# A change to a kernel

A Trainium2 kernel in Tile. Each change is traced through the code before it is run; then its result is given, and at the end why.

## The inputs

From the reference program:

~~~python
D_MODEL = 1024
BATCH = 1
SEQ = 256
DEPTH = 4
GRID_W = 64
CTX_LEN = 256
N_MIXERS = 4
D_FF = 4 * D_MODEL
ALPHA = (2 * DEPTH) ** 0.25
BETA = (8 * DEPTH) ** -0.25
NORM_EPS = 1e-6
ROPE_BASE = 10000.0
QUERY_BLOCK = 128
CHUNK = 64
MLA_HEADS = D_MODEL // 64
MLA_NOPE = 64
MLA_ROPE = 32
MLA_V = 64
MLA_KV_LORA = 4 * MLA_V
MLA_Q_LORA = 3 * MLA_KV_LORA
DIFF_HEAD_DIM = 64
DIFF_HEADS = D_MODEL // (2 * DIFF_HEAD_DIM)
DIFF_WIDTH = DIFF_HEADS * 2 * DIFF_HEAD_DIM
GLA_HEADS = 4
GLA_KEY_DIM = D_MODEL // 2
GLA_VALUE_DIM = D_MODEL
GLA_DK = GLA_KEY_DIM // GLA_HEADS
GLA_DV = GLA_VALUE_DIM // GLA_HEADS
GLA_GATE_RANK = 16
GLA_GATE_NORM = 16.0
GLA_IN_WIDTH = 2 * GLA_KEY_DIM + 2 * GLA_VALUE_DIM + 2 * GLA_GATE_RANK
GDN_HEAD_DIM = 128
GDN_KEY_HEADS = D_MODEL // GDN_HEAD_DIM
GDN_VALUE_HEADS = 2 * GDN_KEY_HEADS
GDN_KEY_DIM = GDN_KEY_HEADS * GDN_HEAD_DIM
GDN_VALUE_DIM = GDN_VALUE_HEADS * GDN_HEAD_DIM
GDN_CONV = 5
N_A = (DEPTH + 3) // 4
N_B = (DEPTH + 2) // 4
~~~

The reference program's inputs, by name, type and shape:

~~~text
x: float32 [1, 256, 1024]
c: float32 [1, 1024]
ctx: float32 [1, 256, 1024]
c_ctx: float32 [1024]
ada_w: float32 [4, 1024, 6144]
ada_b: float32 [4, 6144]
ln1_g: float32 [4, 1024]
ln1_b: float32 [4, 1024]
ln2_g: float32 [4, 1024]
ln2_b: float32 [4, 1024]
mlp_w1: float32 [4, 1024, 4096]
mlp_w2: float32 [4, 4096, 1024]
mla_w_in: float32 [1, 1024, 1056]
mla_q_norm: float32 [1, 768]
mla_kv_norm: float32 [1, 256]
mla_w_qb: float32 [1, 768, 1536]
mla_w_kvb: float32 [1, 256, 2048]
mla_w_out: float32 [1, 1024, 1024]
diff_w_in: float32 [1, 1024, 3072]
diff_lambda_q1: float32 [1, 64]
diff_lambda_k1: float32 [1, 64]
diff_lambda_q2: float32 [1, 64]
diff_lambda_k2: float32 [1, 64]
diff_subln: float32 [1, 128]
diff_w_out: float32 [1, 1024, 1024]
gla_w_in: float32 [1, 1024, 3104]
gla_gate_w_fwd: float32 [1, 16, 512]
gla_gate_b_fwd: float32 [1, 512]
gla_gate_w_bwd: float32 [1, 16, 512]
gla_gate_b_bwd: float32 [1, 512]
gla_norm: float32 [1, 256]
gla_w_out: float32 [1, 1024, 1024]
gdn_w_in: float32 [1, 1024, 6208]
gdn_conv_w: float32 [1, 5, 4096]
gdn_a_log_fwd: float32 [1, 16]
gdn_dt_bias_fwd: float32 [1, 16]
gdn_a_log_bwd: float32 [1, 16]
gdn_dt_bias_bwd: float32 [1, 16]
gdn_norm: float32 [1, 128]
gdn_w_out: float32 [1, 2048, 1024]
~~~

## The kernel

This version passes the check below. Parts that the changes do not touch are left out, as marked.

~~~python
import math
from contextlib import ExitStack
import numpy as np
import concourse.bass as bass
import concourse.tile as tile
from concourse import mybir
from concourse._compat import with_exitstack
F32 = mybir.dt.float32
F32R = mybir.dt.float32r
U32 = mybir.dt.uint32
AF = mybir.ActivationFunctionType
ALU = mybir.AluOpType
AX = mybir.AxisListType
PSUM = bass.MemoryType.PSUM
D = 1024
S = 256
T2 = 512
DEPTH = 4
FF = 4096
ALPHA = (2 * DEPTH) ** 0.25
EPS = 1e-6
KT = D // 128
LAT = (0, S)
CTX = (S, T2)
class Cols:
    def __init__(self):
        self.at, self.n = {}, 0
    def add(self, name, n):
# ... lines 29 to 31 left out
for _n, _w in [("c", 8), ("c_ctx", 8), ("ada_b", 192), ("ln1_g", 32), ("ln1_b", 32), ("ln2_g", 32), ("ln2_b", 32),
               ("mla_q_norm", 6), ("mla_kv_norm", 2), ("diff_subln", 1), ("gla_norm", 2), ("gdn_norm", 1), ("gdn_conv", 160)]:
    COLS.add(_n, _w)
def _cols(v):
    return np.asarray(v).reshape(-1, 128).T
def _wa(w, kc=8):
    k, f = w.shape
    w = w.reshape(k // (128 * kc), kc, 128, f // 128, 128)
    return np.ascontiguousarray(w.transpose(3, 0, 2, 1, 4)).reshape(f // 128, k // (128 * kc), 128, kc * 128)
def _wb(w):
    k, f = w.shape
    w = w.reshape(k // 256, 2, 128, f // 512, 512)
    return np.ascontiguousarray(w.transpose(3, 0, 2, 1, 4)).reshape(f // 512, k // 256, 128, 1024)
def _rope(dim):
    n_freq = dim // 4
    f = np.float32(10000.0) ** (-np.arange(n_freq, dtype=np.float32) / np.float32(n_freq))
    tok = np.arange(S)
    ang = np.concatenate([np.outer(f, (tok // 64).astype(np.float32)), np.outer(f, (tok % 64).astype(np.float32))], 0)
    p = np.arange(128)
    ang = ang[(p % dim) // 2].astype(np.float32)
    sign = np.where(p % 2 == 0, -1.0, 1.0).astype(np.float32)[:, None]
    return [np.cos(ang), np.sin(ang) * sign]
def _layout(x):
    g = {k: np.asarray(v) for k, v in x.items()}
    g["gdn_conv"] = g["gdn_conv_w"][0]
    o = {}
    o["hT"] = np.concatenate([g["x"][0].T.reshape(KT, 128, S), g["ctx"][0].T.reshape(KT, 128, S)], 2)
    o["cols"] = np.concatenate([_cols(g[n]) for n in COLS.at], 1)
    a = g["ada_w"].reshape(DEPTH, KT, 128, 3, 2048)
    o["ada"] = a.transpose(0, 3, 1, 2, 4)
    o["w1"] = np.stack([_wa(g["mlp_w1"][i]) for i in range(DEPTH)])
    o["w2"] = np.stack([_wa(g["mlp_w2"][i]) for i in range(DEPTH)])
    w = g["mla_w_in"][0]
    o["mla_in"] = _wa(np.concatenate([w[:, 768:1024]] + [w[:, 1024:1056]] * 4 + [w[:, :768]], 1))
    w = g["mla_w_qb"][0].reshape(768, 16, 96)
    o["mla_qb"] = _wa(np.concatenate([w[:, :, :64].reshape(768, 1024), w[:, :, 64:].reshape(768, 512)], 1), 6)
# ... lines 68 to 72 left out
    o["diff_qk"] = np.stack([_wa(w[:, :1024])[:, 0], _wa(w[:, 1024:2048])[:, 0]], 1)
    o["diff_v"] = _wb(w[:, 2048:])
    o["diff_out"] = _wa(g["diff_w_out"][0])
    o["lam"] = np.stack([g["diff_lambda_q1"][0], g["diff_lambda_q2"][0], g["diff_lambda_k1"][0], g["diff_lambda_k2"][0]])
    w = g["gla_w_in"][0]
    o["gla_qk"] = np.stack([_wa(w[:, :512])[:, 0], _wa(w[:, 512:1024])[:, 0]], 1)
# ... lines 79 to 81 left out
    wg = np.zeros((33, 2, 512), np.float32)
    for e, d in enumerate(("fwd", "bwd")):
# ... lines 84 to 88 left out
    o["gdn_q"], o["gdn_k"], o["gdn_v"], o["gdn_z"] = (
# ... lines 90 to 92 left out
    o["gdn_out"] = w.transpose(0, 3, 2, 1, 4).reshape(4, 4, 128, 1024)
    gp = np.stack([np.stack([g[f"gdn_{n}_{d}"][0] for d in ("fwd", "bwd")]) for n in ("a_log", "dt_bias")])
    o["gdn_gate"] = np.concatenate([np.repeat(gp[None], 64, 0), np.repeat(gp[None, :, ::-1], 64, 0)], 0)
    t, c = np.arange(128)[:, None], np.arange(128)[None]
# ... lines 97 to 102 stand in the diff
    same = t // 64 == c // 64
    o["tri"] = np.stack([(t <= c) & same, (t > c) & same, (t >= c) & same, (t < c) & same, t <= c, t >= c],
                        1).astype(np.float32)
    o["rope"] = np.concatenate(_rope(32) + _rope(64), 1)
    o["swap"] = np.eye(128, dtype=np.float32)[np.arange(128) ^ 1]
    o["ident"] = np.eye(128, dtype=np.float32)
    return {k: np.ascontiguousarray(v) for k, v in o.items()}
class Trunk:
    def __init__(self, ctx, tc, ins, out, layers=(0, 1, 2, 3), mixers=(0, 1, 2, 3), last=DEPTH - 1):
        self.ctx, self.tc, self.nc, self.I, self.out = ctx, tc, tc.nc, ins, out
        self.layers, self.mixers, self.last = layers, mixers, last
        nc = self.nc
        pool = lambda name, bufs, **k: ctx.enter_context(tc.tile_pool(name=name, bufs=bufs, **k))
# ... lines 116 to 122 stand in the diff
        nc.scalar.preload_act_table_set("natural_log_exp_and_others")
        c = self.const
        self.cols = c.tile([128, COLS.n], F32, name="cols")
        nc.sync.dma_start(self.cols, ins["cols"])
# ... lines 127 to 130 left out
        self.epsc = c.tile([128, 1], F32, name="epsc")
        nc.vector.memset(self.epsc, EPS)
        self.one = c.tile([128, 1], F32, name="one")
        nc.vector.memset(self.one, 1.0)
        self.z = self.big.tile([128, KT, T2], F32, name="z")
    def open_u(self, pool, t=T2):
        p = pool("u", 1)
        self.uh = p.tile([128, KT, t], F32R, name="uh")
        self.ul = p.tile([128, KT, t], F32R, name="ul")
    def col(self, name, i=0, n=None):
        a, w = COLS.at[name]
        n = w if n is None else n
        return self.cols[:, a + i:a + i + n]
    def weights(self, src, width=1024):
# ... lines 145 to 149 left out
        nc.scalar.copy(hi[:, :width], raw[:, :width])
# ... lines 151 to 155 left out
        mm(ps, lhsT=ah, rhs=bl, start=start, stop=False)
        mm(ps, lhsT=ah, rhs=bh, start=False, stop=False)
        mm(ps, lhsT=al, rhs=bh, start=False, stop=stop)
    def proj(self, blocks, n=T2, t0=0, kc=8, x=None, outer=False):
        xh, xl = x or (self.uh, self.ul)
        sl = slice(t0, t0 + n)
        if outer:
# ... lines 163 to 168 left out
            yield from pss
            return
        for b in blocks:
# ... lines 172 to 176 left out
            yield ps
    def silu_small(self, out, x, w):
        nc = self.nc
        e = self.tmp.tile([128, w], F32, name="se")
        nc.scalar.activation(e, x, AF.Exp, scale=-1.0)
# ... lines 182 to 184 left out
    def ada_prepare(self):
# ... lines 186 to 188 left out
        self.sT = self.first.tile([128, KT, 32], F32, name="sT")
        nc.vector.memset(self.sT, 0.0)
        self.silu_small(self.sT[:, :, 0], self.col("c"), KT)
        self.silu_small(self.sT[:, :, 1], self.col("c_ctx"), KT)
    def ada(self, i):
        nc = self.nc
        mods = self.const.tile([128, 48, 2], F32, name=f"mods{i % 2}")
        for grp in range(3):
            ps = self.ax.tile([128, 512], F32, name="ax")
            for k in range(KT):
                ws = []
                for half in range(2):
                    w = self.adap.tile([128, 1024], F32, name="adaw")
                    nc.sync.dma_start(w, self.I["ada"][i, grp, k, :, 1024 * half:1024 * half + 1024])
                    ws.append(w)
                for b in range(4):
                    nc.tensor.matmul(ps[32 * b:32 * b + 32, :], lhsT=self.sT[:, k, :],
                                     rhs=ws[b // 2][:, 512 * (b % 2):512 * (b % 2) + 512], start=k == 0, stop=k == KT - 1)
            y = self.tmp.tile([128, 512], F32, name="t512")
            nc.scalar.copy(y, ps)
            tr = self.ax.tile([128, 512], F32, name="ax")
# ... lines 210 to 212 left out
            for r in range(2):
                nc.vector.tensor_tensor(mods[:, 16 * grp:16 * grp + 16, r].rearrange("p (g s) -> p g s", g=4),
                                        v[:, :, :, r],
                                        self.col("ada_b", 48 * i + 16 * grp, 16).rearrange("p (g s) -> p g s", g=4),
                                        op=ALU.add)
        self.mods = getattr(self, "mods", {})
        self.mods[i] = mods
    def coef(self, i, sub, r):
# ... lines 221 to 224 left out
        a = self.const.tile([128, 8], F32, name=f"cA{sub}{r}")
        b = self.const.tile([128, 8], F32, name=f"cB{sub}{r}")
# ... lines 227 to 229 left out
        else:
            gn, bn, j = ("ln1_g", "ln1_b", i) if sub else ("ln2_g", "ln2_b", i - 1)
            g, be = self.col(gn, 8 * j, 8), self.col(bn, 8 * j, 8)
            nc.vector.scalar_tensor_tensor(a, sc, 1.0, g, op0=ALU.add, op1=ALU.mult)
            nc.vector.scalar_tensor_tensor(b, sc, 1.0, be, op0=ALU.add, op1=ALU.mult)
# ... lines 235 to 237 left out
    def alpha(self, i, sub):
        nc = self.nc
        gn, bn, j = ("ln1_g", "ln1_b", i) if sub else ("ln2_g", "ln2_b", i - 1)
        g = self.const.tile([128, 8], F32, name=f"aG{sub}")
        b = self.const.tile([128, 8], F32, name=f"aB{sub}")
        nc.vector.tensor_scalar_mul(g, self.col(gn, 8 * j, 8), -0.5 * ALPHA)
        nc.vector.tensor_scalar_mul(b, self.col(bn, 8 * j, 8), ALPHA)
        return g, b
    def ln_add(self, d, t):
# ... lines 247 to 254 left out
        if d == 3:
            cp = self.st.tile([128, T2], F32, name="st")
# ... lines 257 to 261 left out
        for e in range(0 if d == 3 else d, d + 1):
            nc.vector.tensor_sub(z[:, e, :t], z[:, e, :t], self.cs[:, :t])
            sq = self.s2 if e == 0 else self.tmp.tile([128, T2], F32, name="t512")
            nc.scalar.square(sq[:, :t], z[:, e, :t])
# ... lines 266 to 268 left out
            nc.vector.tensor_add(self.s2[:, :t], self.s2[:, :t], sq[:, :t])
    def ln_finish(self, t):
        nc = self.nc
        m = self.st.tile([128, T2], F32, name="st")
        nc.tensor.matmul(m[:, :t], lhsT=self.ones, rhs=self.s1[:, :t], start=True, stop=True)
        q = self.st.tile([128, T2], F32, name="st")
        nc.tensor.matmul(q[:, :t], lhsT=self.ones, rhs=self.s2[:, :t], start=True, stop=True)
        mean = self.big.tile([128, T2], F32, name="mean")
        nc.scalar.mul(mean[:, :t], m[:, :t], 1.0 / D)
        v = self.tmp.tile([128, T2], F32, name="t512")
        nc.vector.tensor_mul(v[:, :t], mean[:, :t], mean[:, :t])
        nc.vector.scalar_tensor_tensor(v[:, :t], q[:, :t], 1.0 / D, v[:, :t], op0=ALU.mult, op1=ALU.subtract)
        rstd = self.big.tile([128, T2], F32, name="rstd")
        self.rsqrt(rstd[:, :t], v[:, :t])
# ... lines 283 to 291 stand in the diff
    def normed(self, d, t, mean, rstd):
        nc = self.nc
        n = self.tmp.tile([128, T2], F32, name="t512")
        nc.vector.tensor_sub(n[:, :t], self.z[:, d, :t], mean[:, :t])
        nc.vector.tensor_mul(n[:, :t], n[:, :t], rstd[:, :t])
        return n
    def enter(self, i, sub, t, stats):
        nc = self.nc
        streams = [LAT, CTX][:1 if t == S else 2]
        co = [self.coef(i, sub, r) for r in range(len(streams))]
# ... lines 302 to 304 left out
        for d in range(KT):
            if first:
                n = self.z[:, d, :]
            else:
                n = self.normed(d, t, *stats)
            u = self.tmp.tile([128, T2], F32, name="t512")
            for (a, b), (ca, cb, _) in zip(streams, co):
                nc.vector.tensor_scalar(u[:, a:b], n[:, a:b], ca[:, d:d + 1], cb[:, d:d + 1], op0=ALU.mult, op1=ALU.add)
            nc.scalar.copy(self.uh[:, d, :t], u[:, :t])
# ... lines 314 to 316 left out
            else:
                nc.scalar.activation(self.z[:, d, :t], n[:, :t], AF.Identity, scale=ag[:, d:d + 1], bias=ab[:, d:d + 1])
        self.gates = [g for _, _, g in co]
    def residual(self, d, ps, t):
        nc = self.nc
        for (a, b), g in zip([LAT, CTX][:1 if t == S else 2], self.gates):
            nc.vector.scalar_tensor_tensor(self.z[:, d, a:b], ps[:, a:b], g[:, d:d + 1], self.z[:, d, a:b],
                                           op0=ALU.mult, op1=ALU.add)
    def mlp(self, i, t):
        nc = self.nc
        with self.tc.tile_pool(name=f"hid{i}", bufs=1) as hp:
            for blk in range(4):
                hh = hp.tile([128, 8, T2], F32R, name="hh")
                hl = hp.tile([128, 8, T2], F32R, name="hl")
                for g in range(2):
                    blocks = [self.I["w1"][i, blk * 8 + g * 4 + j, 0] for j in range(4)]
                    for j, ps in enumerate(self.proj(blocks, n=t, outer=blk == 0 and g == 0)):
                        f = g * 4 + j
                        r = self.tmp.tile([128, T2], F32, name="t512")
                        nc.scalar.activation(r[:, :t], ps[:, :t], AF.Relu)
                        nc.vector.tensor_mul(r[:, :t], r[:, :t], r[:, :t])
                        nc.scalar.copy(hh[:, f, :t], r[:, :t])
                        nc.vector.tensor_sub(hl[:, f, :t], r[:, :t], hh[:, f, :t].bitcast(F32))
                for d in range(KT):
# ... lines 341 to 348 left out
    def split(self, hi, lo, x):
        self.nc.scalar.copy(hi, x)
        self.nc.vector.tensor_sub(lo, x, hi.bitcast(F32))
    def rsqrt_sum(self, out, s, n, t):
        nc = self.nc
        ps = self.st.tile([128, T2], F32, name="st")
        nc.tensor.matmul(ps[:, :t], lhsT=self.ones, rhs=s, start=True, stop=True)
        nc.scalar.mul(s, ps[:, :t], 1.0 / n)
        self.rsqrt(out, s)
    def rope(self, x, swapped, tab, out):
        nc = self.nc
        ps = self.ax.tile([128, T2], F32, name="ax")
# ... lines 361 to 365 left out
    def softmax(self, p, ps, n, scale):
# ... lines 367 to 369 left out
        nc.vector.tensor_scalar_mul(m[:, 1:2], m[:, 0:1], -scale)
        nc.scalar.activation(p[:, :n], ps[:, :n], AF.Exp, scale=scale, bias=m[:, 1:2], accum_out=m[:, 2:3])
        nc.vector.reciprocal(m[:, 3:4], m[:, 2:3])
        return m[:, 3:4]
    def out_proj(self, blocks, t, kc=8):
        for d, ps in enumerate(self.proj(blocks, n=t, kc=kc)):
            self.residual(d, ps, t)
            self.ln_add(d, t)
    def mixer0(self, i):
        nc, I = self.nc, self.I
        with ExitStack() as ctx:
            pool = lambda n, b, **k: ctx.enter_context(self.tc.tile_pool(name=n, bufs=b, **k))
            big, vp, gen = pool("mla", 1), pool("mlav", 2), pool("mlag", 12)
            self.sm = pool("mlas", 8)
            rows = lambda: gen.tile([128, T2], F32, name="row")
# ... lines 385 to 389 left out
            def latent(blocks, dst, gain, n):
                raw = []
                ss = rows()
                for j, ps in enumerate(self.proj(blocks)):
# ... lines 394 to 396 left out
                    sq = ss if j == 0 else self.tmp.tile([128, T2], F32, name="t512")
# ... lines 398 to 414 left out
            scale = 96 ** -0.5
# ... lines 416 to 435 left out
                    ol = self.st.tile([128, T2], F32, name="st")
                    oc = self.st.tile([128, T2], F32, name="st")
# ... lines 438 to 453 left out
                            tp = self.ax.tile([128, T2], F32, name="ax")
# ... lines 455 to 475 left out
        ps = [self.acc.tile([128, T2], F32, name="acc") for _ in range(4)]
# ... lines 477 to 486 left out
    def mixer1(self, i):
        nc, I = self.nc, self.I
        lam0 = 0.8 - 0.6 * math.exp(-0.3 * i)
        with ExitStack() as ctx:
            pool = lambda n, b, **k: ctx.enter_context(self.tc.tile_pool(name=n, bufs=b, **k))
            big, gen = pool("diff", 1), pool("diffg", 12)
            self.sm = pool("diffs", 8)
            rows = lambda: gen.tile([128, T2], F32, name="row")
# ... lines 495 to 514 left out
            scale = 64 ** -0.5
            def finish(h):
                sq, rs = rows(), rows()
# ... lines 518 to 552 left out
                        tp = self.ax.tile([128, T2], F32, name="ax")
# ... lines 554 to 558 left out
                    op = self.st.tile([128, T2], F32, name="st")
# ... lines 560 to 567 left out
    def mixer2(self, i):
        nc, I = self.nc, self.I
        with ExitStack() as ctx:
            pool = lambda n, b, **k: ctx.enter_context(self.tc.tile_pool(name=n, bufs=b, **k))
            big, vp, gen = pool("gla", 1), pool("glav", 2), pool("glag", 13)
            sm, sp = pool("glas", 4), pool("glast", 3)
            rows = lambda: gen.tile([128, T2], F32, name="row")
# ... lines 575 to 596 left out
            for h in range(4):
# ... lines 598 to 615 left out
                for e in range(2):
# ... lines 617 to 638 left out
                    sc = self.ax.tile([128, T2], F32, name="ax")
# ... lines 640 to 653 left out
                    sf, ss = first, second
# ... lines 655 to 662 left out
                    kt = self.ax.tile([128, T2], F32, name="ax")
# ... lines 664 to 667 left out
                    st, prev = {}, None
# ... lines 669 to 672 left out
                        up = self.st.tile([128, T2], F32, name="st")
# ... lines 674 to 686 left out
                for tt in (2, 3, 0, 1):
# ... lines 688 to 694 left out
                    sq = self.tmp.tile([128, T2], F32, name="t512")
                    nc.scalar.activation(sq[:, :256], op[:, :256], AF.Square, accum_out=ss4[:, tt:tt + 1])
                rs = sm.tile([128, 4], F32, name="rs")
# ... lines 698 to 702 left out
                for j in range(2):
                    tp = self.ax.tile([128, T2], F32, name="ax")
# ... lines 705 to 707 left out
                    nc.scalar.activation(o[:, 2 * h + j], tp, AF.Copy, scale=gain[:, j:j + 1])
            for f, ps in enumerate(self.proj([I["gla_g"][f] for f in range(8)])):
                sg = self.tmp.tile([128, T2], F32, name="t512")
# ... lines 711 to 714 left out
            self.out_proj([I["gla_out"][d, 0] for d in range(KT)], T2)
    STEPS = ((0, 0), (1, 0), (1, 1), (0, 1))
    def gdn_gates(self, big, rows):
        nc, I = self.nc, self.I
# ... lines 719 to 725 left out
        ps = self.acc.tile([128, T2], F32, name="acc")
# ... lines 727 to 730 left out
        self.stored(lambda o, x: nc.scalar.copy(o, x), ba[0:64], ps[0:64], 2)
        tp = self.ax.tile([128, T2], F32, name="ax")
# ... lines 733 to 743 left out
        bc = lambda n: gate[:, n:n + 1].to_broadcast([128, 4, 2, 16])
        nc.vector.tensor_tensor(x[1], x[1], bc(1), op=ALU.add)
        e, d, y = (big.tile([128, 128], F32, name=f"gt{j}") for j in range(3))
        nc.vector.tensor_scalar_min(d, a, 0.0)
        nc.vector.scalar_tensor_tensor(e, d, 2.0, a, op0=ALU.mult, op1=ALU.subtract)
# ... lines 749 to 753 left out
        nc.vector.tensor_scalar(y, e, 1.0 / 17, 1.0 / 15, op0=ALU.mult, op1=ALU.add)
# ... lines 755 to 757 left out
        nc.vector.scalar_tensor_tensor(y, y, 2.0, d, op0=ALU.mult, op1=ALU.mult)
        nc.vector.scalar_tensor_tensor(y, a, 0.0, y, op0=ALU.max, op1=ALU.add)
        nc.scalar.activation(gate[:, 0], gate[:, 0], AF.Exp)
        nc.vector.tensor_scalar_mul(gate[:, 0], gate[:, 0], -1.0)
        nc.vector.tensor_tensor(x[1], y.rearrange("p (t c h) -> p t c h", t=4, c=2), bc(0), op=ALU.mult)
# ... lines 763 to 776 left out
        for p in range(2):
            nc.vector.tensor_tensor(self.bd[:, p], self.bd[:, p], beta[:, :, p], op=ALU.mult)
# ... lines 779 to 781 left out
    def stored(f, out, x, streams):
        o = out[:, :S * streams].rearrange("p (s w a i) -> p a s w i", w=2, a=2, i=64)
        x = x[:, :S * streams].rearrange("p (s t) -> p s t", t=S)
        for a, v in enumerate((x[:, :, 0:128], x[:, :, 128:256][:, :, ::-1])):
            f(o[:, a], v.rearrange("p s (w i) -> p s w i", w=2))
    @staticmethod
    def tile_of(x, t):
        return x[:, 128 * t:128 * t + 128]
    def half_of(self, x, t, h):
        return x[:, 128 * t + 64 * h:128 * t + 64 * h + 64]
# ... lines 792 to 823 stand in the diff
            nc.vector.tensor_tensor(gm3, self.mask[:, p:p + 1].to_broadcast([128, 8, 64]),
                                    self.g[:, t, p, 8 * grp:8 * grp + 8].unsqueeze(2).to_broadcast([128, 8, 64]), op=ALU.mult)
            dp = self.acc.tile([128, T2], F32, name="acc")
            for h in range(8):
                for a in range(2):
                    r = slice(64 * a, 64 * a + 64)
# ... lines 830 to 842 stand in the diff
            yield
        lu = lm.rearrange("p t h c -> p (t h) c")
        four = lambda: self.x4.tile([128, 32, 32], F32, name="x4")
        xc, x, v = four(), four(), four()
        for q in range(4):
            b = 32 * (q % 2)
            nc.scalar.copy(xc[32 * q:32 * q + 32], lu[32 * q:32 * q + 32, :, b:b + 32])
        sw = lambda a: a.rearrange("p x y -> p y x")
        low = sw if p == 1 else (lambda a: a)
        nc.vector.transpose(out=low(x), in_=sw(xc))
# ... lines 853 to 859 stand in the diff
            w = tmp[:, :n * m].rearrange("p (i c) -> p i c", c=m)
            nc.vector.tensor_tensor(w, x[:, j + 1:, j:j + 1].to_broadcast([128, n, m]), v[:, j:j + 1, :m].to_broadcast([128, n, m]), op=ALU.mult)
            nc.vector.tensor_tensor(v[:, j + 1:, :m], v[:, j + 1:, :m], w, op=ALU.subtract)
            cost += 0.12 + 0.0021 * n * m
            if cost > 1.0:
                cost = 0.0
                yield
# ... lines 867 to 869 left out
        yield
# ... lines 871 to 873 left out
        for a in range(2):
            for b in range(2):
                nc.scalar.copy(uc[quad(a, b), :, 32 * b:32 * b + 32], un[quad(a, b)])
# ... lines 877 to 880 left out
        yield
        for u0 in (0, 16):
            yp = self.ax.tile([128, T2], F32, name="ax")
            zp = self.ax.tile([128, T2], F32, name="ax")
# ... lines 885 to 888 left out
            nc.scalar.copy(y[:, u0:u0 + 16].rearrange("p u c -> p (u c)"), yp)
            yield
# ... lines 891 to 893 left out
                    nc.tensor.matmul(zp[quad(a, k), 32 * u:32 * u + 32], lhsT=y[r, u0 + u], rhs=un[r, u0 + u], start=True, stop=True)
            for a in range(2):
                nc.scalar.mul(uc[quad(a, k), u0:u0 + 16, 32 * (1 - k):32 * (1 - k) + 32],
                              zp[quad(a, k)].rearrange("p (u c) -> p u c", c=32), -1.0)
# ... lines 898 to 911 stand in the diff
        for t in range(4):
            ps = self.acc.tile([128, T2], F32, name="acc")
            for j in range(4):
                k = self.kT[4 * grp + j]
# ... lines 916 to 919 left out
            nc.scalar.copy(self.kk[t].rearrange("p k c -> p (k c)"), ps[:, :256])
# ... lines 921 to 923 left out
            for j in range(4):
                for a in range(2):
                    nc.tensor.matmul(ps[64 * a:64 * a + 64, 64 * j:64 * j + 64], lhsT=self.half_of(self.kT[4 * grp + j], t, a),
                                     rhs=self.half_of(self.qT(4 * grp + j), t, a), start=True, stop=True)
            for p in range(2):
                self.kq[p, t] = self.kkp.tile([128, 4, 64], F32, name=f"kq{p}{t}")
                nc.vector.tensor_tensor(self.kq[p, t], ps[:, :256].rearrange("p (k c) -> p k c", k=4),
                                        self.mask[:, 2 + p:3 + p].to_broadcast([128, 4, 64]), op=ALU.mult)
    def qT(self, h):
        return self.z[:, h, S:]
    def gdn_value(self, h):
        nc, I = self.nc, self.I
        (ps,) = self.proj([I["gdn_v"][h]])
# ... lines 937 to 939 left out
        tp = self.ax.tile([128, T2], F32, name="ax")
# ... lines 941 to 943 left out
        nc.scalar.copy(v, tp)
        nc.sync.dma_start(self.spill[f"v{h // 4}"][:, :, h % 4], v.rearrange("p (t d) -> p t d", t=4))
    def gdn_gate(self, h):
        nc, I = self.nc, self.I
# ... lines 948 to 951 left out
    def gdn_chain(self, sub):
        nc = self.nc
        grp, ho = sub // 2, 4 * (sub % 2)
# ... lines 955 to 958 left out
        st = [self.stp.tile([128, 4, 128], F32, name="S") for _ in range(2)]
        row = [slice(64 * a, 64 * a + 64) for a in range(2)]
        hv = lambda j: slice(4 * sub + j, 4 * sub + j + 1)
        for stream in (1, 0):
# ... lines 963 to 965 left out
            for p in range(2):
                uc.append(self.ucp.tile([128, 2, 4, 64], F32, name="uc"))
                src = self.spill[f"uc{grp}{p}"].rearrange("p (t h) c -> p t h c", t=4)
                nc.sync.dma_start(uc[p], src[:, 2 * stream:2 * stream + 2, ho:ho + 4])
                if stream == 0:
                    at.append(self.atp.tile([128, 2, 4, 64], F32, name="at"))
                    nc.sync.dma_start(at[p], self.spill[f"at{grp}{p}"].rearrange("p t (h c) -> p t h c", h=8)[:, :, ho:ho + 4])
            kt = self.ktk.tile([128, 2, 2, 128], F32, name="kt")
            tp = self.ax.tile([128, T2], F32, name="ax")
            for j in range(2):
                for w in range(2):
                    nc.tensor.transpose(tp[:, 256 * w + 128 * j:256 * w + 128 * j + 128],
                                        self.tile_of(self.kT[2 * sub + j], 2 * stream + w), self.ident)
            nc.scalar.copy(kt.rearrange("p w j d -> p (w j d)"), tp)
            for step, (w, p) in enumerate(self.STEPS):
# ... lines 981 to 983 left out
                def state_times(x):
                    ps = self.acc.tile([128, T2], F32, name="acc")
                    for j in range(2):
                        for a in range(2):
                            nc.tensor.matmul(ps[row[a], 256 * j:256 * j + 256], lhsT=self.half_of(x(2 * sub + j), t, a),
                                             rhs=flat(st[dirn[a]][:, 2 * j:2 * j + 2]), start=True, stop=True)
                    return quad(ps)
                r = v[:, w]
                if not start:
                    ks = state_times(lambda h: self.kT[h])
                    r = quad(self.rows())
                    for j in range(4):
                        nc.vector.scalar_tensor_tensor(r[:, j], ks[:, j], self.neg[:, p, t, hv(j)], v[:, w, j], op0=ALU.mult, op1=ALU.add)
                vn = quad(self.ax.tile([128, T2], F32, name="ax"))
# ... lines 998 to 1009 left out
                if not ends:
                    ups = [quad(self.st.tile([128, T2], F32, name="st")) for _ in range(2)]
                    for j in range(2):
                        for a in range(2):
                            nc.tensor.matmul(flat(ups[a][:, 2 * j:2 * j + 2]), lhsT=kt[row[a], w, j], rhs=flat(vd[row[a], 2 * j:2 * j + 2]),
                                             start=True, stop=True)
                    for a in range(2):
                        s, up = st[dirn[a]], ups[a]
                        if start:
                            nc.scalar.copy(flat(s), flat(up))
                        else:
                            for j in range(4):
                                nc.vector.scalar_tensor_tensor(s[:, j], s[:, j], self.dl[:, a, t, p, hv(j)], up[:, j],
                                                               op0=ALU.mult, op1=ALU.add)
                if stream == 0:
                    av = quad(self.ax.tile([128, T2], F32, name="ax"))
                    for j in range(4):
                        for a in range(2):
                            nc.tensor.matmul(av[row[a], j], lhsT=at[p][row[a], w, j], rhs=va[row[a], j], start=True, stop=True)
                    for j in range(4):
                        if p == 0:
                            nc.scalar.activation(o[:, w, j], qs[:, j], AF.Copy, scale=self.eg[:, p, t, hv(j)])
                        else:
                            nc.vector.scalar_tensor_tensor(o[:, w, j], qs[:, j], self.eg[:, p, t, hv(j)], o[:, w, j], op0=ALU.mult, op1=ALU.add)
                    nc.vector.tensor_add(o[:, w], o[:, w], av)
                yield
    def gdn_finish(self, sub):
        nc, I, o = self.nc, self.I, self.o[sub]
        ss = self.sm.tile([128, 2, 4], F32, name="ss")
        rs = self.sm.tile([128, 2, 4], F32, name="rs")
        sz = self.zp.tile([128, 4, S], F32, name="sz")
        nc.sync.dma_start(sz, self.spill[f"z{sub}"])
        for w in range(2):
            for j in range(4):
                sq = self.tmp.tile([128, T2], F32, name="t512")
                nc.scalar.activation(sq[:, :128], o[:, w, j], AF.Square, accum_out=ss[:, w, j:j + 1])
        f = lambda x: x.rearrange("p w j -> p (w j)")
        nc.vector.tensor_scalar_mul(f(ss), f(ss), 1.0 / 128)
        self.rsqrt(f(rs), f(ss))
        for w in range(2):
            for j in range(4):
                nc.vector.tensor_scalar_mul(o[:, w, j], o[:, w, j], rs[:, w, j:j + 1])
        yield
        yh = self.yp.tile([128, 4, S], F32R, name="yh")
        yl = self.yp.tile([128, 4, S], F32R, name="yl")
        for j in range(4):
            tp = self.ax.tile([128, T2], F32, name="ax")
# ... lines 1057 to 1061 left out
            for a in range(2):
                nc.vector.scalar_tensor_tensor(nat(y, a), v[:, a], self.gnorm, nat(sz[:, j], a), op0=ALU.mult, op1=ALU.mult)
            self.split(yh[:, j], yl[:, j], y[:, :S])
        yield
        for dp in range(4):
# ... lines 1067 to 1075 left out
            yield
    def mixer3(self, i, stats):
        nc = self.nc
        with ExitStack() as ctx:
# ... lines 1080 to 1082 left out
            big, self.ktp = pool("gdn", 1), pool("gdnk", 8)
            dram = pool("gdnd", 1, space=bass.MemoryType.DRAM)
            self.gnorm = big.tile([128, 1], F32, name="gnorm")
            nc.vector.tensor_scalar_mul(self.gnorm, self.col("gdn_norm"), -0.5)
            self.kT, self.o = {}, {}
# ... lines 1088 to 1093 left out
                    self.spill[f"uc{g}{p}"] = dram.tile([128, 32, 64], F32, name=f"uc{g}{p}")
                    self.spill[f"at{g}{p}"] = dram.tile([128, 2, 512], F32, name=f"at{g}{p}")
            with ExitStack() as c1:
# ... lines 1097 to 1112 stand in the diff
                        for f, a in l:
                            f(a)
                            yield
                values = lambda a, b: [(self.gdn_value, h) for h in range(a, b)]
                gates = lambda a, b: [(self.gdn_gate, h) for h in range(a, b)]
                def weave(main, side, n):
                    for k, _ in enumerate(main):
                        for _ in range(int((k + 1) * n) - int(k * n)):
                            next(side, None)
                def solves(grp):
                    for p in range(2):
                        yield from self.gdn_solve(grp, p)
# ... lines 1125 to 1133 left out
                s = solves(1)
                weave(jobs(values(8, 16), gates(0, 16)), s, 2.2)
                for _ in s:
                    pass
# ... lines 1138 to 1145 stand in the diff
                def together(*gens):
                    gens = list(gens)
                    while gens:
                        gens = [g for g in gens if next(g, gens) is not gens]
                def finish(a, b):
                    yield from self.gdn_finish(a)
                    yield from self.gdn_finish(b)
                together(self.gdn_chain(0), self.gdn_chain(1))
# ... lines 1154 to 1159 stand in the diff
            nc.sync.dma_start(self.z[:, d, :], self.I["hT"][d])
        stats = None
        early = [i for i in self.layers if i < DEPTH - 1]
# ... lines 1163 to 1168 stand in the diff
            self.ada_prepare()
            self.ada(0)
            for i in early:
                self.enter(i, 0, T2, stats)
                if i in self.mixers:
                    getattr(self, f"mixer{i}")(i)
                else:
                    for d in range(KT):
                        self.ln_add(d, T2)
                stats = self.ln_finish(T2)
                self.enter(i, 1, T2, stats)
                if i + 1 in self.layers:
# ... lines 1181 to 1205 stand in the diff
def kernel(**inputs):
    import concourse.bacc as bacc
    from concourse.bass_utils import run_bass_kernel_spmd
    nc = bacc.Bacc("TRN2", target_bir_lowering=False, num_devices=1)
    arrays = {f"in_{k}": v for k, v in _layout(inputs).items()}
    ins = {k[3:]: nc.dram_tensor(k, v.shape, mybir.dt.from_np(v.dtype), kind="ExternalInput").ap()
           for k, v in arrays.items()}
    out = nc.dram_tensor("out_hT", (KT, 128, S), F32, kind="ExternalOutput").ap()
# ... lines 1214 to 1216 left out
    got = np.asarray(r.results[0]["out_hT"])
    return np.ascontiguousarray(got.reshape(1, D, S).transpose(0, 2, 1))
~~~

## The check

Each version is built for the chip and then run in the instruction-level simulator with its race detector on. The run must end, and the outputs must be finite and agree with the reference within bounds. A version can fail by a data race, a semaphore race, a deadlock, NaN or inf, wrong values, a read of memory that it has not written, or a refusal by the build. The simulator fills memory that was never written with NaN and refuses most reads of bytes that still belong to an earlier tile. Tile gives a tile its slot at its first write; tiles of one tag take their slots in the order in which the code first writes them, while other ready work may be reordered; a deadlock over slots is found when the kernel is built.

## Change 1, to the kernel above

~~~diff
--- before.py
+++ after.py
@@ -97,6 +97,7 @@
     same = t // 64 == c // 64
     o["gdn_tri"] = np.stack([(t <= c) & same, (t >= c) & same, (t > c) & same, (t < c) & same,
                              (t < 64) & (c >= 0), (t >= 64) & (c >= 0)], 1).astype(np.float32)
+    o["gdn_spread"] = np.repeat((np.eye(6) * np.array([-0.5] * 4 + [-0.5 * 128 ** -0.5] * 2))[:, :, None], 128, 2).astype(np.float32)
     t, c = np.arange(128)[:, None] % 64, np.arange(64)[None]
     o["gdn_mask"] = np.stack([t > c, t < c, t <= c, t >= c], 1).astype(np.float32)
     t, c = np.arange(128)[:, None], np.arange(128)[None]
@@ -116,7 +117,6 @@
         self.const = pool("const", 1)
         self.big = pool("big", 1)
         self.wraw = pool("wraw", 2)
-        self.tmp = pool("tmp", 4)
         self.acc = pool("acc", 4, space=PSUM)
         self.st = pool("st", 2, space=PSUM)
         self.ax = pool("ax", 2, space=PSUM)
@@ -283,9 +283,9 @@
         return mean, rstd
     def rsqrt(self, out, x):
         nc = self.nc
-        nc.scalar.activation(out, x, AF.Ln, bias=self.epsc)
+        nc.scalar.activation(out, x, AF.Ln, bias=self.epsc[:out.shape[0]])
         nc.scalar.activation(out, out, AF.Exp, scale=-0.5)
-        w = self.tmp.tile([128, T2], F32, name="t512")[:, :out.shape[1]]
+        w = self.tmp.tile([128, T2], F32, name="t512")[:out.shape[0], :out.shape[1]]
         nc.scalar.square(w, out)
         nc.vector.scalar_tensor_tensor(w, x, EPS, w, op0=ALU.add, op1=ALU.mult)
         nc.vector.scalar_tensor_tensor(out, w, 3.0, out, op0=ALU.subtract, op1=ALU.mult)
@@ -792,32 +792,29 @@
     def conv(self, ps, ch, streams):
         nc = self.nc
         n = S * streams
-        xp = self.xp[self.nxp % len(self.xp)]
-        self.nxp += 1
-        x3 = lambda j: xp[:, :streams, j:j + S]
-        nc.scalar.copy(x3(2), ps[:, :n].rearrange("p (s t) -> p s t", t=S))
+        x = ps[:, :n].rearrange("p (s t) -> p s t", t=S)
         y = self.rows()
         y3 = y[:, :n].rearrange("p (s t) -> p s t", t=S)
         w = lambda j: self.col("gdn_conv", 32 * j + ch, 1)
         nc.scalar.activation(y[:, :n], ps[:, :n], AF.Copy, scale=w(2))
         for j in (0, 1, 3, 4):
-            nc.vector.scalar_tensor_tensor(y3, x3(j), w(j), y3, op0=ALU.mult, op1=ALU.add)
+            a, b = max(2 - j, 0), S - max(j - 2, 0)
+            nc.vector.scalar_tensor_tensor(y3[:, :, a:b], x[:, :, a + j - 2:b + j - 2], w(j), y3[:, :, a:b], op0=ALU.mult, op1=ALU.add)
         return y
-    def gdn_key(self, block, ch, streams, scale, out):
+    def gdn_key(self, block, ch, streams):
         nc = self.nc
         n = S * streams
         (ps,) = self.proj([block], n=n)
         y = self.conv(ps, ch, streams)
-        x = self.rows()
+        x, sq = self.xs.tile([128, T2], F32, name="x"), self.rows()
         self.stored(lambda o, i: nc.scalar.activation(o, i, AF.Silu), x, y, streams)
-        sq, rs = self.rows(), self.rows()
         nc.scalar.square(sq[:, :n], x[:, :n])
-        self.rsqrt_sum(rs[:, :n], sq[:, :n], 1, n)
-        nc.vector.scalar_tensor_tensor(out, x[:, :n], -0.5 * scale, rs[:, :n], op0=ALU.mult, op1=ALU.mult)
+        return x, sq
     def gdn_solve(self, grp, p):
         nc = self.nc
         lm = self.lpool.tile([128, 4, 8, 64], F32, name="L")
         at = self.spill[f"at{grp}{p}"]
+        gams = []
         for t in range(4):
             gm = self.rows()
             gm3 = gm.rearrange("p (h s) -> p h s", h=8)
@@ -830,13 +827,15 @@
                     nc.tensor.matmul(dp[r, 64 * h:64 * h + 64], lhsT=gm3[r, h], rhs=self.tri[r, p, r], start=True, stop=True)
             gam = self.rows()
             nc.scalar.activation(gam, dp, AF.Exp)
+            gams.append(gam)
+        yield
+        for t, gam in enumerate(gams):
             if t < 2:
                 w = self.rows()
                 nc.vector.tensor_tensor(w.rearrange("p (k a c) -> p k a c", k=4, a=2),
                                         gam.rearrange("p (k a c) -> p k a c", k=4, a=2),
                                         self.kq[p, t].unsqueeze(2).to_broadcast([128, 4, 2, 64]), op=ALU.mult)
                 nc.sync.dma_start(at[:, t], w)
-            yield
             for h in range(8):
                 nc.vector.scalar_tensor_tensor(lm[:, t, h], gam[:, 64 * h:64 * h + 64], self.beta[:, t, p, 8 * grp + h:8 * grp + h + 1],
                                                self.kk[t][:, h // 2], op0=ALU.mult, op1=ALU.mult)
@@ -853,7 +852,7 @@
         nc.gpsimd.memset(v, 0.0)
         nc.gpsimd.memset(v.rearrange("p i j -> p (i j)")[:, ::33], 1.0)
         yield
-        tmp = self.rows()
+        tmp = self.outer.tile([128, T2], F32, name="outer")
         cost = 0.0
         for j in range(31):
             n, m = 31 - j, j + 1
@@ -898,14 +897,27 @@
             yield
         nc.sync.dma_start(self.spill[f"uc{grp}{p}"], uc)
     def gdn_keys(self, grp):
-        I = self.I
-        for j in range(4):
-            h = 4 * grp + j
-            self.kT[h] = self.ktp.tile([128, T2], F32, name="kT")
-            self.gdn_key(I["gdn_k"][h], 8 + h, 2, 1.0, self.kT[h])
+        nc, I = self.nc, self.I
+        ss = self.st.tile([128, T2], F32, name="st")
+        xs = []
+        for j in range(8):
+            h, key = 4 * grp + j % 4, j < 4
+            n = T2 if key else S
+            x, sq = self.gdn_key(I["gdn_k" if key else "gdn_q"][h], (8 if key else 0) + h, 2 if key else 1)
+            r, c = (j, 0) if key else (4 + (j - 4) // 2, S * (j % 2))
+            nc.tensor.matmul(ss[0:6, c:c + n], lhsT=self.pick[:, 5 - r:11 - r], rhs=sq[:, :n], start=j == 0, stop=j == 7)
+            xs.append((x, r, c, n))
             yield
-            self.gdn_key(I["gdn_q"][h], h, 1, 128 ** -0.5, self.qT(h))
-            yield
+        v, rs = self.rows()[0:6], self.rows()[0:6]
+        nc.scalar.copy(v, ss[0:6])
+        self.rsqrt(rs, v)
+        for j, (x, r, c, n) in enumerate(xs):
+            bc = self.ax.tile([128, T2], F32, name="ax")
+            nc.tensor.matmul(bc[:, :n], lhsT=self.spread[0:6, r], rhs=rs[:, c:c + n], start=True, stop=True)
+            h = 4 * grp + j % 4
+            if j < 4:
+                self.kT[h] = self.ktp.tile([128, T2], F32, name="kT")
+            nc.vector.tensor_mul(self.kT[h] if j < 4 else self.qT(h), x[:, :n], bc[:, :n])
     def gdn_products(self, grp):
         nc = self.nc
         self.kk, self.kq = {}, {}
@@ -1097,16 +1109,16 @@
                 pool = opener(c1)
                 self.open_u(pool)
                 self.wsp = pool("wsp3", 3)
+                self.tmp = pool("gdng", 13)
+                self.rows = lambda: self.tmp.tile([128, T2], F32, name="t512")
                 self.enter(i, 0, T2, stats)
-                gen = pool("gdng", 15)
-                self.rows = lambda: gen.tile([128, T2], F32, name="row")
                 self.lpool, self.x4, self.ucp, self.kkp = pool("gdnl", 1), pool("gdnx", 4), pool("gdnu", 1), pool("gdnkk", 1)
-                xp = pool("gdnxp", 1)
-                self.xp = [xp.tile([128, 2, S + 4], F32, name=f"xp{j}") for j in range(2)]
-                self.nxp = 0
-                for x in self.xp:
-                    nc.gpsimd.memset(x[:, :, 0:2], 0.0)
-                    nc.gpsimd.memset(x[:, :, S + 2:S + 4], 0.0)
+                self.xs, self.outer, const = pool("gdnxs", 8), pool("gdnt", 1), pool("gdnc", 1)
+                self.pick = const.tile([128, 11], F32, name="pick")
+                nc.vector.memset(self.pick, 0.0)
+                nc.vector.memset(self.pick[:, 5:6], 1.0)
+                self.spread = const.tile([6, 6, 128], F32, name="spread")
+                nc.sync.dma_start(self.spread, self.I["gdn_spread"])
                 self.gdn_gates(big, self.rows)
                 def jobs(*lists):
                     for l in lists:
@@ -1138,8 +1150,7 @@
             with ExitStack() as c2:
                 pool = opener(c2)
                 self.wsp = pool("wsp3b", 2)
-                gen = pool("gdng2", 8)
-                self.rows = lambda: gen.tile([128, T2], F32, name="row")
+                self.tmp = pool("gdng2", 12)
                 self.stp, self.op, self.zp, self.yp = pool("gdns", 8), pool("gdno", 4), pool("gdnz", 2), pool("gdny", 1)
                 self.vp, self.ktk, self.ucp, self.atp, self.sm = (pool("gdnv", 5), pool("gdnkt", 5), pool("gdnu2", 8),
                                                                   pool("gdna", 4), pool("gdnsm", 2))
@@ -1154,6 +1165,15 @@
                 together(self.gdn_chain(2), self.gdn_chain(3), finish(0, 1))
                 for _ in finish(2, 3):
                     pass
+    def store(self, i, t, stats):
+        nc = self.nc
+        g = self.const.tile([128, 8], F32, name="aG0")
+        nc.vector.tensor_scalar_mul(g, self.col("ln2_g", 8 * i, 8), -0.5)
+        for d in range(KT):
+            n = self.normed(d, t, *stats)
+            nc.vector.tensor_scalar(n[:, :t], n[:, :t], g[:, d:d + 1], self.col("ln2_b", 8 * i + d, 1),
+                                    op0=ALU.mult, op1=ALU.add)
+            nc.sync.dma_start(self.out[d, :, :t], n[:, :t])
     def run(self):
         nc = self.nc
         for d in range(KT):
@@ -1163,6 +1183,7 @@
         with ExitStack() as ctx:
             pool = lambda n, b: ctx.enter_context(self.tc.tile_pool(name=n, bufs=b))
             self.open_u(pool)
+            self.tmp = pool("tmp", 4)
             self.wsp = pool("wsp", 5)
             self.adap = pool("adap", 3)
             self.first = pool("first", 1)
@@ -1181,25 +1202,20 @@
                     self.ada(i + 1)
                 self.mlp(i, T2)
                 stats = self.ln_finish(T2)
-        t = T2
+            if DEPTH - 1 not in self.layers:
+                self.store(i, T2, stats)
         if DEPTH - 1 in self.layers:
             i, t = DEPTH - 1, S
             self.mixer3(i, stats)
             with ExitStack() as ctx:
                 pool = lambda n, b: ctx.enter_context(self.tc.tile_pool(name=n, bufs=b))
                 self.open_u(pool, S)
+                self.tmp = pool("tmp4", 8)
                 self.wsp = pool("wsp4", 6)
                 stats = self.ln_finish(t)
                 self.enter(i, 1, t, stats)
                 self.mlp(i, t)
-                stats = self.ln_finish(t)
-        g = self.const.tile([128, 8], F32, name="aG0")
-        nc.vector.tensor_scalar_mul(g, self.col("ln2_g", 8 * i, 8), -0.5)
-        for d in range(KT):
-            n = self.normed(d, t, *stats)
-            nc.vector.tensor_scalar(n[:, :t], n[:, :t], g[:, d:d + 1], self.col("ln2_b", 8 * i + d, 1),
-                                    op0=ALU.mult, op1=ALU.add)
-            nc.sync.dma_start(self.out[d, :, :t], n[:, :t])
+                self.store(i, t, self.ln_finish(t))
 @with_exitstack
 def tile_trunk(ctx, tc, ins, out, **kw):
     Trunk(ctx, tc, ins, out, **kw).run()
~~~

### Trace

1. Hunks in order.
- `_layout`: adds `gdn_spread`, shape [6,6,128], fp32.
- `__init__`: the global `tmp` pool (4 slots of 2 KiB) goes.
- `rsqrt`: `epsc` and `w` are cut to `out.shape[0]` partitions.
- `conv`: reads PSUM `ps` directly; the padded `xp` copies go.
- `gdn_key`: returns `x` (pool `xs`) and `sq`.
- `gdn_solve`: four `gam` tiles are built, then one yield, then the products; scratch moves to tag `outer`.
- `gdn_keys`: `ss` in `st`, eight matmuls through `pick`, one `rsqrt` on [6,512], then eight spreads through `ax`.
- `mixer3` c1: `tmp` = `gdng` with 13 slots, also serving `rows`; `xs` 8, `outer` 1, constants. c2: `tmp` = `gdng2` with 12 slots.
- `store`, `run`: the ending becomes a method; `tmp` has 4 slots for the early layers and 8 in `tmp4`.

2. Does each use of `self.tmp` find an open pool? The early block sets it before `self.ada_prepare()`, whose `silu_small` needs it. C1 sets it before `self.enter(i, 0, T2, stats)`. C2 replaces it before the chains and `gdn_finish`. The tail sets `tmp4` before `ln_finish`. `self.rows = lambda: self.tmp.tile(...)` looks `self.tmp` up on each call, so in c2 it reaches `gdng2`, not the closed c1 pool. `stats` lives in `self.big`, which stays open. Both `store` calls stand inside their `with` block. The pool lifetimes hold in all printed lines.

3. Convolution bounds. The old read was `xp[j+t]` with `x[t]` at position t+2, so tap j reads x[t+j-2].
- j=0: a=2, b=256; x[0:254] goes to y[2:256].
- j=1: a=1, b=256; x[0:255].
- j=3: a=0, b=255; x[1:256].
- j=4: a=0, b=254; x[2:256].
Every slice pair is of equal length, and the omitted edges had multiplied zeros. The stream axis stays separate, so nothing crosses from latent to context. Tap 2 writes all of y first. The operands are one PSUM tensor, one SBUF tensor and a [128,1] scalar. The Trainium skill's PSUM page allows a VectorE instruction at most one tensor input from PSUM, which this keeps. ACT and DVE both read the `ps` bank, but each DVE step also needs ACT's y, so they cannot overlap. The slot of `ps` is released after tap 4.

4. Does `pick` choose the right row? Column 5 is one. `self.pick[:, 5 - r:11 - r]` is six wide; its column m is pick column 5-r+m, which is one only at m=r. For r=0 the slice is 5:11, for r=5 it is 0:6, both inside 11 columns. The matmul has K=128, M=6, output ss[0:6], all legal from partition 0. Both memsets precede the reads in program order, and Tile orders them.

5. Does the long accumulation in `ss` keep its values? j=0: r=0, c=0, n=512, start true; all 512 columns of rows 0 to 5 are overwritten and their bits set. j=1 to 3 add sums in rows 1 to 3 and zeros elsewhere. j=4: r=4, c=0, n=256. j=5: r=4, c=256. j=6 and j=7 do the same for row 5. No later start occurs in that bank. Could another group's start clear it? The skill's PSUM page states that `first_mm` clears only the bank that holds the output; `ss` has its own bank in `st`, while the woven projections and solves use `acc` and `ax` in the printed lines. A stop flag on j=7 alone leaves columns 0:256 without one; that page states that setting `last_mm` has no observable effect on hardware. The read `nc.scalar.copy(v, ss[0:6])` follows all eight and touches only written rows.

6. Values through the spread. `rsqrt` ends with `(w - 3.0) * out`, about -2/sqrt(x). The diagonal of `gdn_spread` holds -0.5 for four rows and -0.5·128^-0.5 for two. `lhsT=self.spread[0:6, r]` is [6,128], with entry (k,m) nonzero only at k=r. With rhs rs[0:6, c:c+n], the output on every partition is the scale times rs[r]: for keys 1/sqrt, for queries 1/sqrt(128) more. This equals the removed `-0.5 * scale`. Query 5 reads row 4, columns 256:512, where its sum was put. `rsqrt` works on `epsc[:6]` and `w[:6,:512]`; unwritten partitions of `v`, `rs` and `w` are never read. The DMA fills [6,6,128] from an array of that shape under the key `gdn_spread`.

7. The multiply writes `self.kT[h]` for j<4 (n=512) and `self.qT(h)`, z's context half (256), for the rest. `x` was fully written by `stored`: 512 positions for two streams, 256 for one. `bc` is the only PSUM input. The context half of z was last written and read by `enter` before any key, and later z work uses t=S.

8. Slots of `xs`: eight x tiles are live to the tail of group 0, and eight slots exist. Group 1's first x takes one after the tail multiply, which stands earlier in the code. `kT` takes eight of eight `ktp` slots over both groups. The tail runs only on a ninth advance of the generator; the printed `weave` exhausts its main by a `for`. The caller of `gdn_keys` is left out, so that point stays unseen.

9. Slots of the merged `t512` tag, 13 in c1. At the first yield of `gdn_solve`, four `gam` tiles are live; while building the fourth, `gm` adds one. A key job adds `y` and `sq`, and holds neither over a yield. The tail adds `v`, `rs` and `w`: 4+3=7. A product step adds one `w` to at most four gams. The 31-step scratch, held across many yields, is now in `outer`, whose next user starts after the previous solve. Rows in `gdn_gates` and `gdn_value` are partly left out, but no printed use nears 13. In c2, 12 slots replace 8+4, so the merged tag has no fewer than both together.

10. Solve order: `self.kq[p, t]`, beta and `kk` are read in the second loop with the matching t, and each `gam` comes from its own dp. Four dp tiles pass through four `acc` banks, each released by its Exp. Yields fall from two per t to one per t plus one; pacing changes, but the printed drain `for _ in s` finishes the rest. `zp` is first written after the yield that follows `yp`'s copy, so `bc` can use `ax` in between without a cycle.

11. Space in c1. Old: 8192 (tmp) + 30720 + 4160 (two xp of 2080) = 43072 bytes. New: 26624 + 16384 + 2048 + 44 + 3072 = 48172 bytes. Growth is about 5100 bytes. A rough sum of the visible c1 tiles comes near the 208 KiB that the skill's SBUF page gives as usable, but the tiles of `gdn_gates`, part of the constants and `mixer3`'s opening lines are left out. The total cannot be formed, and this stays the one open risk of a build refusal. The tail context gains 8 KiB but has no mixer pools.

12. Weighing: no printed line leads to a fault. The riskiest new access is the read of `ss[0:6]` after eight partial groups; it is closed by `start=j == 0` on a matmul that covers all 512 columns and six rows. Behind it rank the c1 space, not summable here, and the unseen caller of `gdn_keys`. The forecast is that this version passes.

Verdict before the run: it passes the check (chance of passing: 84 in 100).

### Result

The version passed the check.

## Why change 1 passed

A near version was refused by the build:

~~~text
AssertionError: activation bias partition size mismatch: AP[0] has 128 partitions, AP[1] has 6 partitions
  line 1200, in run: self.mixer3(i, stats)
  line 1138, in mixer3: for _ in self.gdn_keys(0):
  line 914, in gdn_keys: self.rsqrt(rs, v)
  line 287, in rsqrt: nc.scalar.activation(out, x, AF.Ln, bias=self.epsc)
~~~

From that version to this one (the hunks that bear on the fault; 7 others are left out):

~~~diff
--- before.py
+++ after.py
@@ -285,7 +284,7 @@
     def rsqrt(self, out, x):
         nc = self.nc
-        nc.scalar.activation(out, x, AF.Ln, bias=self.epsc)
+        nc.scalar.activation(out, x, AF.Ln, bias=self.epsc[:out.shape[0]])
         nc.scalar.activation(out, out, AF.Exp, scale=-0.5)
-        w = self.tmp.tile([128, T2], F32, name="t512")[:, :out.shape[1]]
+        w = self.tmp.tile([128, T2], F32, name="t512")[:out.shape[0], :out.shape[1]]
         nc.scalar.square(w, out)
         nc.vector.scalar_tensor_tensor(w, x, EPS, w, op0=ALU.add, op1=ALU.mult)
~~~

The easiest place to break was the shared `rsqrt`, because `gdn_keys` is its first printed caller with a six-partition operand: `v, rs = self.rows()[0:6], self.rows()[0:6]`. The near version kept `bias=self.epsc`, a [128, 1] tile, and the build stopped there: "AP[0] has 128 partitions, AP[1] has 6 partitions".

Here `bias=self.epsc[:out.shape[0]]` gives six. The scratch `w` is cut the same way. The near version stopped before reaching it, so what a 128-partition `w` would do beside six-partition operands is not run. In the old kernel the printed `rsqrt` calls had 128-partition operands, so the full bias fitted.

The values hold as well. `start=j == 0` covers all 512 columns of rows 0 to 5, later groups add zeros outside their own row, and `gdn_spread` carries the -0.5 that cancels the -2 left by `rsqrt`.

The near run stopped in `gdn_keys(0)`, so it says nothing of the later parts of c1 or of whether its pools would have fitted. The other hunks between the two versions are not printed, so their scratch pools cannot be compared here.

On a chip. No chip run of this version is shown, and a pass in the simulator leaves that open.

The trace in hindsight. The forecast was right. Steps 5 and 6 carried it: the row sums survive in `ss`, and the scales multiply back correctly. Step 6 noted "`rsqrt` works on `epsc[:6]`" but never said that the full bias would be refused, so the risk behind the near version was touched rather than closed. The recount of step 11 agrees: 43072 and 48172 bytes, growth 5100. Steps 8, 9 and 11 rested partly on left-out lines. The pass settles the space in c1 and the slot counts for this build. The near version's message prints `for _ in self.gdn_keys(0):`, which drains group 0 and its tail; the caller for group 1 is still not shown, though the correct result implies that its tail ran.

To carry over. When a helper written for 128 partitions gets its first caller with fewer, check each tile it brings itself, the activation bias first, for the caller's partition count.
